# The cw1 weight pieces move from the shared w_raw ring to a ring of their own inside uT_hi and uT_lo

A Trainium2 kernel in raw Bass, reviewed for correctness before it was run.

## The reference

~~~python
import jax, jax.numpy as jnp
from jax import lax
import numpy as np
D_MODEL = 2048
BATCH = 1
SEQ = 256
DEPTH = 2
HEAD_DIM = 128
MLA_HEADS = 4
MLA_Q_LORA = 512
MLA_KV_LORA = 256
MLA_NOPE = 128
MLA_ROPE = 64
MLA_V = 128
FOX_HEADS = 4
NSA_HEADS = 8
NSA_KV_GROUPS = 2
NSA_GQA = NSA_HEADS // NSA_KV_GROUPS
NSA_CMP_LEN = 32
NSA_CMP_STRIDE = 16
NSA_CMP_HIDDEN = 512
NSA_SLC_BLOCK = 64
NSA_TOPK = 16
NSA_WINDOW = 512
NSA_SLC_Q_BLOCK = 64
W_MLA = MLA_HEADS * MLA_V
W_FOX = FOX_HEADS * HEAD_DIM
W_NSA = NSA_HEADS * HEAD_DIM
D_MIX = W_MLA + W_FOX + W_NSA
NSA_KV = NSA_KV_GROUPS * HEAD_DIM
IN_SPLITS = (MLA_Q_LORA, MLA_KV_LORA, MLA_ROPE,
             W_FOX, W_FOX, W_FOX, FOX_HEADS,
             W_NSA, NSA_KV, NSA_KV, NSA_KV, NSA_KV, NSA_KV, NSA_KV, 3 * NSA_HEADS)
IN_COLS = sum(IN_SPLITS)
Q_BLOCK = 128
ROPE_THETA = 500000.0
PARTIAL_ROT = HEAD_DIM // 4
D_FF = 4 * D_MODEL
MAX_POS_OFFSET = 1024
EPS = 1e-6
NEG = -1e30
BIG = 1e30
kernel_name = 'hybrid_mla_fox_nsa_block'
f32 = jnp.float32
def rms_norm(x, gain):
    x32 = x.astype(f32)
    y = x32 * lax.rsqrt(jnp.mean(x32 * x32, axis=-1, keepdims=True) + EPS)
    return (y * gain.astype(f32)).astype(x.dtype)
def rotary(x, positions, rot_dim):
    half = rot_dim // 2
    inv_freq = ROPE_THETA ** (-jnp.arange(half, dtype=f32) / half)
    ang = positions.astype(f32)[..., None] * inv_freq
    ang = ang.reshape(ang.shape[:2] + (1,) * (x.ndim - 3) + (half,))
    cos, sin = jnp.cos(ang), jnp.sin(ang)
    xf = x.astype(f32)
    x1, x2, rest = xf[..., :half], xf[..., half:rot_dim], xf[..., rot_dim:]
    out = jnp.concatenate([x1 * cos - x2 * sin, x2 * cos + x1 * sin, rest], axis=-1)
    return out.astype(x.dtype)
def causal_block_attention(q, k, v, scale, decay=None):
    B, S, H, Dk = q.shape
    nb = S // Q_BLOCK
    key_pos = jnp.arange(S)
    qb = q.reshape(B, nb, Q_BLOCK, H, Dk).swapaxes(0, 1)
    xs = (jnp.arange(nb), qb)
    if decay is not None:
        dk_all = decay.transpose(0, 2, 1)
        xs = xs + (decay.reshape(B, nb, Q_BLOCK, H).swapaxes(0, 1),)
    def block(args):
        i, q_blk = args[0], args[1]
        s = jnp.einsum('bqhd,bkhd->bhqk', q_blk, k).astype(f32) * scale
        if decay is not None:
            s = s + args[2].transpose(0, 2, 1)[..., None] - dk_all[:, :, None, :]
        qpos = i * Q_BLOCK + jnp.arange(Q_BLOCK)
        s = jnp.where(key_pos[None, :] <= qpos[:, None], s, NEG)
        p = jax.nn.softmax(s, axis=-1).astype(v.dtype)
        return jnp.einsum('bhqk,bkhd->bqhd', p, v)
    o = lax.map(block, xs)
    return o.swapaxes(0, 1).reshape(B, S, H, v.shape[-1])
def mla_mixer(cq, ckv, kr, positions, q_norm, w_uq, kv_norm, w_ukv):
    B, S, _ = cq.shape
    q = (rms_norm(cq, q_norm) @ w_uq).reshape(B, S, MLA_HEADS, MLA_NOPE + MLA_ROPE)
    kv = (rms_norm(ckv, kv_norm) @ w_ukv).reshape(B, S, MLA_HEADS, MLA_NOPE + MLA_V)
    q_rope = rotary(q[..., MLA_NOPE:], positions, MLA_ROPE)
    k_rope = rotary(kr, positions, MLA_ROPE)
    q_full = jnp.concatenate([q[..., :MLA_NOPE], q_rope], axis=-1)
    k_full = jnp.concatenate(
        [kv[..., :MLA_NOPE], jnp.broadcast_to(k_rope[:, :, None, :], (B, S, MLA_HEADS, MLA_ROPE))], axis=-1)
    o = causal_block_attention(q_full, k_full, kv[..., MLA_NOPE:], (MLA_NOPE + MLA_ROPE) ** -0.5)
    return o.reshape(B, S, W_MLA)
def fox_mixer(q, k, v, f_logit, b_f):
    B, S, _ = q.shape
    shp = (B, S, FOX_HEADS, HEAD_DIM)
    log_f = jax.nn.log_sigmoid(f_logit.astype(f32) + b_f.astype(f32))
    cum = lax.cumsum(log_f, axis=1)
    o = causal_block_attention(q.reshape(shp), k.reshape(shp), v.reshape(shp), HEAD_DIM ** -0.5, decay=cum)
    return o.reshape(B, S, W_FOX)
def nsa_compress(tok, pos_emb, w1, w2):
    B, S, G, D = tok.shape
    n_cmp = (S - NSA_CMP_LEN) // NSA_CMP_STRIDE + 1
    idx = np.arange(n_cmp)[:, None] * NSA_CMP_STRIDE + np.arange(NSA_CMP_LEN)[None, :]
    blk = tok[:, idx] + pos_emb[None, None, :, None, :]
    blk = blk.transpose(0, 1, 3, 2, 4).reshape(B, n_cmp, G, NSA_CMP_LEN * D)
    return jax.nn.gelu(blk @ w1) @ w2
def nsa_cmp_slc(q, k_cmp, v_cmp, k_slc, v_slc):
    B, S, G, Hg, D = q.shape
    n_cmp = k_cmp.shape[1]
    n_slc = S // NSA_SLC_BLOCK
    top_k = min(NSA_TOPK, n_slc)
    scale = D ** -0.5
    c_start = np.arange(n_cmp) * NSA_CMP_STRIDE
    cmp_end = jnp.asarray(c_start + NSA_CMP_LEN - 1)
    s_start = np.arange(n_slc) * NSA_SLC_BLOCK
    ov = np.minimum(c_start[:, None] + NSA_CMP_LEN, s_start[None, :] + NSA_SLC_BLOCK) - np.maximum(c_start[:, None], s_start[None, :])
    overlap = jnp.asarray((np.clip(ov, 0, None) / NSA_CMP_LEN).astype(np.float32))
    k_sb = k_slc.reshape(B, n_slc, NSA_SLC_BLOCK, G, D).transpose(0, 3, 1, 2, 4)
    v_sb = v_slc.reshape(B, n_slc, NSA_SLC_BLOCK, G, D).transpose(0, 3, 1, 2, 4)
    nq = S // NSA_SLC_Q_BLOCK
    qc = q.reshape(B, nq, NSA_SLC_Q_BLOCK, G, Hg, D).swapaxes(0, 1)
    b_ix = jnp.arange(B)[:, None, None, None]
    g_ix = jnp.arange(G)[None, :, None, None]
    j = jnp.arange(n_slc)
    def chunk(args):
        i, q_c = args
        t = i * NSA_SLC_Q_BLOCK + jnp.arange(NSA_SLC_Q_BLOCK)
        s = jnp.einsum('bqghd,bngd->bghqn', q_c, k_cmp).astype(f32) * scale
        valid = cmp_end[None, :] <= t[:, None]
        s = jnp.where(valid, s, NEG)
        p = jax.nn.softmax(s, axis=-1) * jnp.any(valid, axis=-1)[:, None].astype(f32)
        o_cmp = jnp.einsum('bghqn,bngd->bqghd', p.astype(v_cmp.dtype), v_cmp)
        imp = jnp.einsum('bghqn,nm->bgqm', p, overlap)
        cur = t // NSA_SLC_BLOCK
        forced = (j[None, :] == 0) | (j[None, :] == cur[:, None]) | (j[None, :] == cur[:, None] - 1)
        future = j[None, :] > cur[:, None]
        imp = jnp.where(forced, BIG, jnp.where(future, NEG, imp))
        _, sel = lax.top_k(imp, top_k)
        sel_ok = sel <= cur[None, None, :, None]
        k_g = k_sb[b_ix, g_ix, sel]
        v_g = v_sb[b_ix, g_ix, sel]
        tok = sel[..., None] * NSA_SLC_BLOCK + jnp.arange(NSA_SLC_BLOCK)
        m = (tok <= t[None, None, :, None, None]) & sel_ok[..., None]
        s2 = jnp.einsum('bqghd,bgqksd->bgqhks', q_c, k_g).astype(f32) * scale
        s2 = jnp.where(m[:, :, :, None], s2, NEG).reshape(B, G, NSA_SLC_Q_BLOCK, Hg, top_k * NSA_SLC_BLOCK)
        p2 = jax.nn.softmax(s2, axis=-1).astype(v_g.dtype).reshape(B, G, NSA_SLC_Q_BLOCK, Hg, top_k, NSA_SLC_BLOCK)
        o_slc = jnp.einsum('bgqhks,bgqksd->bqghd', p2, v_g)
        return o_cmp, o_slc
    o_cmp, o_slc = lax.map(chunk, (jnp.arange(nq), qc))
    return (o_cmp.swapaxes(0, 1).reshape(B, S, G, Hg, D),
            o_slc.swapaxes(0, 1).reshape(B, S, G, Hg, D))
def nsa_window(q, k, v):
    B, S, G, Hg, D = q.shape
    span = NSA_WINDOW + Q_BLOCK
    kp = jnp.pad(k, ((0, 0), (NSA_WINDOW, 0), (0, 0), (0, 0)))
    vp = jnp.pad(v, ((0, 0), (NSA_WINDOW, 0), (0, 0), (0, 0)))
    nb = S // Q_BLOCK
    qb = q.reshape(B, nb, Q_BLOCK, G, Hg, D).swapaxes(0, 1)
    def block(args):
        i, q_blk = args
        start = i * Q_BLOCK
        k_blk = lax.dynamic_slice_in_dim(kp, start, span, axis=1)
        v_blk = lax.dynamic_slice_in_dim(vp, start, span, axis=1)
        t = start + jnp.arange(Q_BLOCK)
        s_pos = start - NSA_WINDOW + jnp.arange(span)
        m = (s_pos[None, :] <= t[:, None]) & (t[:, None] - s_pos[None, :] < NSA_WINDOW) & (s_pos[None, :] >= 0)
        s = jnp.einsum('bqghd,bkgd->bghqk', q_blk, k_blk).astype(f32) * (D ** -0.5)
        s = jnp.where(m, s, NEG)
        p = jax.nn.softmax(s, axis=-1).astype(v_blk.dtype)
        return jnp.einsum('bghqk,bkgd->bqghd', p, v_blk)
    o = lax.map(block, (jnp.arange(nb), qb))
    return o.swapaxes(0, 1).reshape(B, S, G, Hg, D)
def nsa_mixer(q, kc, vc, ks, vs, kw, vw, gate_logit, positions, pos_k, pos_v, ck_w1, ck_w2, cv_w1, cv_w2):
    B, S, _ = q.shape
    kv_shape = (B, S, NSA_KV_GROUPS, HEAD_DIM)
    q = rotary(q.reshape(B, S, NSA_KV_GROUPS, NSA_GQA, HEAD_DIM), positions, PARTIAL_ROT)
    kc = rotary(kc.reshape(kv_shape), positions, PARTIAL_ROT)
    ks = rotary(ks.reshape(kv_shape), positions, PARTIAL_ROT)
    kw = rotary(kw.reshape(kv_shape), positions, PARTIAL_ROT)
    k_cmp = nsa_compress(kc, pos_k, ck_w1, ck_w2)
    v_cmp = nsa_compress(vc.reshape(kv_shape), pos_v, cv_w1, cv_w2)
    o_cmp, o_slc = nsa_cmp_slc(q, k_cmp, v_cmp, ks, vs.reshape(kv_shape))
    o_win = nsa_window(q, kw, vw.reshape(kv_shape))
    g = jax.nn.sigmoid(gate_logit.astype(f32)).reshape(B, S, NSA_KV_GROUPS, NSA_GQA, 3).astype(q.dtype)
    o = g[..., 0:1] * o_cmp + g[..., 1:2] * o_slc + g[..., 2:3] * o_win
    return o.reshape(B, S, W_NSA)
def hybrid_layer(x, c_act, positions, ada_w, ada_b, norm_mix, norm_mlp, w_in, fox_b_f,
                 mla_q_norm, mla_w_uq, mla_kv_norm, mla_w_ukv,
                 nsa_pos_k, nsa_pos_v, nsa_cmp_k_w1, nsa_cmp_k_w2, nsa_cmp_v_w1, nsa_cmp_v_w2,
                 out_norm, w_out, mlp_w1, mlp_w2):
    mod = c_act @ ada_w + ada_b
    sh_a, sc_a, gt_a, sh_m, sc_m, gt_m = jnp.split(mod[:, None, :], 6, axis=-1)
    h = rms_norm(x, norm_mix) * (1.0 + sc_a) + sh_a
    split_points = np.cumsum(IN_SPLITS)[:-1].tolist()
    (cq, ckv, kr, fq, fk, fv, ff,
     nq, nkc, nvc, nks, nvs, nkw, nvw, ng) = jnp.split(h @ w_in, split_points, axis=-1)
    o_mla = mla_mixer(cq, ckv, kr, positions, mla_q_norm, mla_w_uq, mla_kv_norm, mla_w_ukv)
    o_fox = fox_mixer(fq, fk, fv, ff, fox_b_f)
    o_nsa = nsa_mixer(nq, nkc, nvc, nks, nvs, nkw, nvw, ng, positions,
                      nsa_pos_k, nsa_pos_v, nsa_cmp_k_w1, nsa_cmp_k_w2, nsa_cmp_v_w1, nsa_cmp_v_w2)
    g_mla, g_fox, g_nsa = jnp.split(out_norm, [W_MLA, W_MLA + W_FOX])
    o = jnp.concatenate([rms_norm(o_mla, g_mla), rms_norm(o_fox, g_fox), rms_norm(o_nsa, g_nsa)], axis=-1)
    x = x + gt_a * (o @ w_out)
    h = rms_norm(x, norm_mlp) * (1.0 + sc_m) + sh_m
    u = jnp.square(jax.nn.relu(h @ mlp_w1))
    return x + gt_m * (u @ mlp_w2)
def setup_inputs(seed: int = 0) -> dict:
    key = jax.random.key(seed)
    ks = iter(jax.random.split(key, 32))
    def dense(shape, fan_in, s=1.0):
        return jax.random.normal(next(ks), shape, f32) * (s * fan_in ** -0.5)
    def gain(shape):
        return 1.0 + 0.02 * jax.random.normal(next(ks), shape, f32)
    L = DEPTH
    x = jax.random.normal(next(ks), (BATCH, SEQ, D_MODEL), f32)
    c = jax.random.normal(next(ks), (BATCH, D_MODEL), f32)
    positions = (jax.random.randint(next(ks), (BATCH, 1), 0, MAX_POS_OFFSET, dtype=jnp.int32)
                 + jnp.arange(SEQ, dtype=jnp.int32)[None, :])
    return {
        'x': x,
        'c': c,
        'positions': positions,
        'ada_w': dense((L, D_MODEL, 6 * D_MODEL), D_MODEL),
        'ada_b': 0.02 * jax.random.normal(next(ks), (L, 6 * D_MODEL), f32),
        'norm_mix': gain((L, D_MODEL)),
        'norm_mlp': gain((L, D_MODEL)),
        'w_in': dense((L, D_MODEL, IN_COLS), D_MODEL),
        'fox_b_f': jax.random.uniform(next(ks), (L, FOX_HEADS), f32, minval=1.0, maxval=4.0),
        'mla_q_norm': gain((L, MLA_Q_LORA)),
        'mla_w_uq': dense((L, MLA_Q_LORA, MLA_HEADS * (MLA_NOPE + MLA_ROPE)), MLA_Q_LORA),
        'mla_kv_norm': gain((L, MLA_KV_LORA)),
        'mla_w_ukv': dense((L, MLA_KV_LORA, MLA_HEADS * (MLA_NOPE + MLA_V)), MLA_KV_LORA),
        'nsa_pos_k': 0.1 * jax.random.normal(next(ks), (L, NSA_CMP_LEN, HEAD_DIM), f32),
        'nsa_pos_v': 0.1 * jax.random.normal(next(ks), (L, NSA_CMP_LEN, HEAD_DIM), f32),
        'nsa_cmp_k_w1': dense((L, NSA_CMP_LEN * HEAD_DIM, NSA_CMP_HIDDEN), NSA_CMP_LEN * HEAD_DIM),
        'nsa_cmp_k_w2': dense((L, NSA_CMP_HIDDEN, HEAD_DIM), NSA_CMP_HIDDEN),
        'nsa_cmp_v_w1': dense((L, NSA_CMP_LEN * HEAD_DIM, NSA_CMP_HIDDEN), NSA_CMP_LEN * HEAD_DIM),
        'nsa_cmp_v_w2': dense((L, NSA_CMP_HIDDEN, HEAD_DIM), NSA_CMP_HIDDEN),
        'out_norm': gain((L, D_MIX)),
        'w_out': dense((L, D_MIX, D_MODEL), D_MIX),
        'mlp_w1': dense((L, D_MODEL, D_FF), D_MODEL),
        'mlp_w2': dense((L, D_FF, D_MODEL), D_FF),
        'final_norm': gain((D_MODEL,)),
    }
def reference(x, c, positions, ada_w, ada_b, norm_mix, norm_mlp, w_in, fox_b_f,
              mla_q_norm, mla_w_uq, mla_kv_norm, mla_w_ukv,
              nsa_pos_k, nsa_pos_v, nsa_cmp_k_w1, nsa_cmp_k_w2, nsa_cmp_v_w1, nsa_cmp_v_w2,
              out_norm, w_out, mlp_w1, mlp_w2, final_norm):
    c_act = jax.nn.silu(c)
    for l in range(DEPTH):
        x = hybrid_layer(x, c_act, positions, ada_w[l], ada_b[l], norm_mix[l], norm_mlp[l], w_in[l], fox_b_f[l],
                         mla_q_norm[l], mla_w_uq[l], mla_kv_norm[l], mla_w_ukv[l],
                         nsa_pos_k[l], nsa_pos_v[l], nsa_cmp_k_w1[l], nsa_cmp_k_w2[l],
                         nsa_cmp_v_w1[l], nsa_cmp_v_w2[l],
                         out_norm[l], w_out[l], mlp_w1[l], mlp_w2[l])
    return rms_norm(x, final_norm)
_drawn_inputs = setup_inputs
def setup_inputs(seed=0):
    import zlib
    import numpy as np
    out = dict(_drawn_inputs(seed))
    spreads = {}
    factors = {'norm_mix': 4.883,
     'norm_mlp': 2.987,
     'mla_q_norm': 8.0,
     'mla_kv_norm': 8.0,
     'nsa_pos_k': 8.0,
     'nsa_pos_v': 2.841,
     'out_norm': 4.41,
     'final_norm': 2.807}
    for name, (base, spread) in spreads.items():
        noise = np.random.default_rng([zlib.crc32(name.encode()), seed]).standard_normal(out[name].shape)
        drawn = base * np.exp(spread * noise) if base else spread * noise
        out[name] = __import__('jax').numpy.asarray(drawn.astype(out[name].dtype))
    for name, factor in factors.items():
        out[name] = (out[name] * factor).astype(out[name].dtype)
    return out
~~~

## The kernel before

This version passed the check below.

Parts that the change does not touch are left out, as marked.

~~~python
import numpy as np
from contextlib import ExitStack
import concourse.bass as bass
from concourse import mybir
F32 = mybir.dt.float32
F32R = mybir.dt.float32r
I32 = mybir.dt.int32
ALU = mybir.AluOpType
ACT = mybir.ActivationFunctionType
AX = mybir.AxisListType
P = 128
D = 2048
SEQ = 256
LAYERS = 2
KT = D // P
FF = 4 * D
EPS = 1e-6
NEG = -1e30
MLA_SCALE = (128 + 64) ** -0.5
HEAD_SCALE = 128 ** -0.5
THETA = 500000.0
TWO_PI = 2 * np.pi
CHUNKS = {
# ... lines 24 to 31 left out
ORDER = []
# ... lines 33 to 42 left out
CLUSTER = 2
CLUSTER_LAST = {}
# ... lines 45 to 49 left out
FRONT = len(ORDER)
assert FRONT == 158 and ORDER.count("cw1") == 32, FRONT
OUT_KT = [0, 2, 8, 10, 12, 14, 4, 6]
OUT_SPLIT = {0: "omla0", 2: "omla1", 4: "ofox0", 6: "ofox1", 8: "onsa0", 10: "onsa1", 12: "onsa2", 14: "onsa3"}
SUPERS = 4
MLP_LEN = SUPERS * 64
LAYER = FRONT + MLP_LEN
RING, RAW = 4, 7
ALL = LAYERS * LAYER
# ... lines 59 to 65 left out
PIECES = []
# ... lines 67 to 72 left out
SPLIT_PIECES = [Q for Q, (l, chunk, p) in enumerate(PIECES) if chunk != "cw1"]
LO_NO = {Q: i for i, Q in enumerate(SPLIT_PIECES)}
def acc_of(chunk):
    return CHUNKS[chunk][3] if type(chunk) is str else (8 * chunk[0] + chunk[1] + 1) % 3
LAST_PIECE, ACC_USE = {}, {}
# ... lines 78 to 83 left out
UNITS = [("mla", h) for h in range(4)] + [("slc", 7), ("win", 7)] + \
        [("slc", 0), ("slc", 1), ("slc", 2), ("win", 0), ("win", 1), ("win", 2)] + \
        [("slc", h) for h in range(3, 7)] + [("win", h) for h in range(3, 7)] + [("fox", h) for h in range(4)]
NU = len(UNITS)
UNIT_NO = {u: i for i, u in enumerate(UNITS)}
SLOTS = [0, 1, 2, 3, 4, 5, None, None] + list(range(6, 20)) + [None, None] + list(range(20, 24)) + [None, None]
SLOT_AT = [62, 65, 68, 71, 74, 77, 80, 83] + [95, 97, 99, 101, 103, 105, 109, 110, 112, 113, 114, 115, 117, 118] + \
          [120, 121] + [128, 129, 131, 133, 135, 137]
assert len(SLOTS) == len(SLOT_AT)
NQ_T = {0: "nqa0", 1: "nqa0", 2: "nqa1", 3: "nqb0", 4: "nqb0", 5: "nqb1", 6: "nqb1", 7: "nq7"}
PE_PRE, PE_POST, SIDE = {}, {}, {}
T_NO, T_BANK = {}, {}
ADA_BLOCKS = []
def side(Q, step, prio):
    SIDE.setdefault(Q, []).append((prio, len(SIDE[Q]), step))
def t_step(l, at, name, side_at, bank=0, prio=2, pre=False):
    (PE_PRE if pre else PE_POST).setdefault(at, []).append(("T", l, name))
    T_BANK[l, name] = bank
# ... lines 102 to 131 left out
for l in range(LAYERS):
    F = l * LAYER
    M = F + FRONT
# ... lines 135 to 268 left out
BORDERS = [FRONT, LAYER, LAYER + FRONT, ALL]
HALF_NO = {(0, "wo3"): 1, (0, (SUPERS - 1, 7)): 2, (1, "wo3"): 3, (1, (SUPERS - 1, 7)): 4}
PACKS = 2
T_COUNT = [PACKS, 0]
moved = {}
for Q in sorted(PE_POST):
    last = Q - Q % LAYER + CLUSTER_LAST.get(Q % LAYER, Q % LAYER)
    moved[last] = moved.get(last, []) + PE_POST[Q]
PE_POST = moved
for Q in range(ALL):
    for kind, l, name in PE_PRE.get(Q, []) + PE_POST.get(Q, []):
        if kind == "slot" or kind == "T" and name == "csc" or kind == "csc" and name:
            continue
        name = "csc" if kind == "csc" else name
        T_NO[l, name] = T_COUNT[T_BANK[l, name]]
        T_COUNT[T_BANK[l, name]] += 1
SPLIT_KINDS = ("n1_", "n2_", "cq0", "cq1", "ckv0", "ofox", "omla", "onsa", "u0_", "u1_", "u2_", "u3_")
SPLIT_NO, X_NO, RESIDUALS = {}, {}, 0
TILE_ORDER, DVE_ORDER, x_count = [], [], 0
for Q in range(ALL + 4):
    if Q < ALL:
        DVE_ORDER.append(("lo", Q))
    for step in SIDE.get(Q, []):
        if step[0] == "T" and step[2].startswith(SPLIT_KINDS):
            SPLIT_NO[step[1], step[2]] = len(SPLIT_NO)
            if step[2][:3] in ("n1_", "n2_") and step[2][3] in "ab":
                SPLIT_NO[step[1], step[2] + "2"] = len(SPLIT_NO)
        elif step[0] == "resid":
            x_count += 1
            X_NO[step[1], step[2]] = x_count
            if len(step) == 5:
                X_NO[step[1], step[2], step[4]] = x_count
        elif step[0] == "ada":
            DVE_ORDER.append(("ada", step[1]))
DVE_ORDER = [("ada", n) for n in range(16)] + DVE_ORDER
assert [n for k, n in DVE_ORDER if k == "ada"] == list(range(16 * len(ADA_BLOCKS))), "tiles out of order"
TILES = 16 * len(ADA_BLOCKS)
FIRST_RING = 8
FIRST_TILES = 64
BLOCK_NO = {b: i for i, b in enumerate(ADA_BLOCKS)}
def ada_of(l, name):
    if name[:4] == "next":
        return BLOCK_NO[1, name[4], int(name[5])]
    if name[:3] == "ada":
        return BLOCK_NO[l, name[3], int(name[4])]
    return BLOCK_NO[l, "H", int(name[3]) // 2]
COLUMNS_NO = {}
for la, kind, b in ADA_BLOCKS:
    if kind in "AM":
        COLUMNS_NO[la, "1" if kind == "A" else "2", b] = len(COLUMNS_NO) + 1
ADA_LAST = {}
for (l, name) in T_NO:
    if name[:3] in ("ada", "nex", "gtm"):
        blk_no = ada_of(l, name)
        if name[:3] != "gtm" or name[3] in "13":
            ADA_LAST[blk_no] = (l, name)
assert len(ADA_LAST) == len(ADA_BLOCKS)
DVE_AT = {e: i for i, e in enumerate(DVE_ORDER)}
LOADS = []
IN_RING = [e for e in DVE_ORDER if e[0] == "lo" or e[1] >= FIRST_TILES]
RING_NO = {e: i for i, e in enumerate(IN_RING)}
free = -1
for i, (what, n) in enumerate(IN_RING):
    if i >= RAW:
        free = max(free, DVE_AT[IN_RING[i - RAW]])
    if what == "lo" and n < 24:
        free = max(free, DVE_AT["lo", n - 5] if n >= 5 else DVE_AT["ada", 8 + n])
    LOADS.append((free, DVE_AT[what, n], "w" if what == "lo" else "ada", n))
for n in range(FIRST_TILES):
    LOADS.append((DVE_AT["ada", n - FIRST_RING] if n >= FIRST_RING else -1, DVE_AT["ada", n], "ada", n))
LOADS.sort()
Y_SLOT, Y_NO, Y_BEFORE = {}, {}, {}
y_count, y_last = [0, 0], [None, None]
for l in range(LAYERS):
    names = ["n1y0" if l == 0 else "n1y0a", "n1y1", "n1y2", "n1y3"] + ["cq", "ckv", "kc", "vc", "uq0", "uq1", "kv0", "vs", "kv1", "nqa", "nqb",
                                             "fq", "fk"]
    for i, name in enumerate(names + ["n2y0a", "n2y1", "n2y2", "n2y3"] + [(s, j) for s in range(SUPERS) for j in range(4)]):
        slot = i % 2 if i < len(names) else (i - len(names)) % 2
        Y_SLOT[l, name], Y_NO[l, name], Y_BEFORE[l, name] = slot, y_count[slot], y_last[slot]
        y_count[slot] += 1
        y_last[slot] = (l, name)
        if type(name) is str and name[3:] == "0a":
            second = name[:3] + "0b"
            Y_SLOT[l, second], Y_NO[l, second], Y_BEFORE[l, second] = slot, y_count[slot], None
            y_count[slot] += 1
            y_last[slot] = (l, second)
Y_LAST_T = {"cq": "cq1", "ckv": "kr", "kc": "kcT", "vc": "ks", "uq0": "uq0r", "uq1": "uq1r", "vs": "kw", "kv0": "k0",
            "kv1": "k1", "nqa": "nqa1", "nqb": "nqb1", "fq": "fq1", "fk": "fk1"}
Y_LAST_SPLIT = {"cq": "cq1", "ckv": "ckv0"}
for j in range(4):
    for n in ("n1", "n2"):
        Y_LAST_T[f"{n}y{j}"] = f"{n}_{2 * j + 1}"
        Y_LAST_SPLIT[f"{n}y{j}"] = f"{n}_{2 * j + 1}"
        Y_LAST_T[f"{n}y0b"], Y_LAST_SPLIT[f"{n}y0b"] = f"{n}_b", f"{n}_b2"
RMS = [(0, "n1", None)]
for l in range(LAYERS):
    RMS += [(l, name, None) for name in ("cq", "ckv", "omla", "onsa", "ofox")]
    RMS += [(l, "n2", 0), (l, "n2", 1), (l + 1, "n1", 0), (l + 1, "n1", 1)]
GAINS = 54
G_MIX, G_MLP, G_OUT, G_Q, G_KV = 0, 16, 32, 48, 52
def trunk(nc, x, c, positions, inv_freq, ada_w, ada_b, norm_mix, norm_mlp, w_in, fox_b_f, mla_q_norm, mla_w_uq,
          mla_kv_norm, mla_w_ukv, nsa_pos_k, nsa_pos_v, cmp_k_w1, cmp_k_w2, cmp_v_w1, cmp_v_w2,
          out_norm, w_out, mlp_w1, mlp_w2, final_norm, out):
    with ExitStack() as ctx:
        def sb(name, shape, dt=F32):
            return ctx.enter_context(nc.sbuf_tensor(name, shape, dt))
        def sem(name):
            return ctx.enter_context(nc.semaphore(name))
        X = sb("X", [P, 2, D])
        hT_hi, hT_lo = sb("hT_hi", [P, KT, SEQ], F32R), sb("hT_lo", [P, KT, SEQ], F32R)
        uT_hi, uT_lo = sb("uT_hi", [P, KT, SEQ], F32R), sb("uT_lo", [P, KT, SEQ], F32R)
        w_raw = sb("w_raw", [P, RAW, 2, 512])
        w_hi, w_lo = sb("w_hi", [P, RING, 2, 512], F32R), sb("w_lo", [P, RING, 2, 512], F32R)
        ada_acc = sb("ada_acc", [P, 1024])
        ybuf = sb("ybuf", [P, 2, 2, 512])
        arena = sb("arena", [P, 12544])
        ident, ones, causal = sb("ident", [P, P]), sb("ones", [P, P]), sb("causal", [P, P])
        gcols = sb("gcols", [P, LAYERS * GAINS + KT])
        bcols = sb("bcols", [P, LAYERS, 96])
        posT = sb("posT", [P, LAYERS, 2, 32])
        ada_A, ada_M = sb("ada_A", [P, 2, 16]), sb("ada_M", [P, 2, 16])
        scale_A, scale_M, gate_cols = sb("scale_A", [P, KT]), sb("scale_M", [P, KT]), sb("gate_cols", [P, KT])
        silu_c = sb("silu_c", [P, KT])
        cos, sin = sb("cos", [P, 2, 32]), sb("sin", [P, 2, 32])
        rope_a, rope_b = sb("rope_a", [P, P]), sb("rope_b", [P, P])
        halves = sb("halves", [P, 2])
        fbias = sb("fbias", [P, LAYERS, 4])
        cmask = sb("cmask", [P, 2, 16])
        any_ok = sb("any_ok", [P, 2])
        Rsel = sb("Rsel", [32, P])
        I2 = sb("I2", [P, 32])
        bmask = sb("bmask", [P, 8])
        small = sb("small", [P, 176])
# ... lines 402 to 414 left out
        SS = {name: small[:, 152 + 2 * i:154 + 2 * i] for i, name in enumerate(("cq", "ckv", "omla", "onsa", "ofox"))}
        def area(at, n):
            return arena[:, at:at + n]
        MQ, O_MLA = area(0, 1024).rearrange("p (h t) -> p h t", h=4), area(0, 1024).rearrange("p (h m n) -> p h m n", h=4, m=2)
        MQR, MKR = (area(at, 512).rearrange("p (a t) -> p a t", a=2) for at in (1024, 5888))
# ... lines 420 to 422 left out
        MK = area(1792, 1024).rearrange("p (h t) -> p h t", h=4)
        hpre, hid = area(1792, 512), area(2304, 128).rearrange("p (j r) -> p j r", j=4)
        hx, ht, kcmp = area(2432, 128), area(2560, 128), area(2688, 32)
        FK = area(1792, 1024).rearrange("p (h t) -> p h t", h=4)
        MV = area(2816, 1024).rearrange("p (m n) -> p m n", m=2)
        VBD = area(2816, 1024).rearrange("p (h n) -> p h n", h=8)
        FV = area(2816, 1024).rearrange("p (m n) -> p m n", m=2)
        GTM = area(1792, 2048)
        KS, KW = (area(3840 + 512 * i, 512).rearrange("p (g t) -> p g t", g=2) for i in range(2))
        VS, VW = (area(4864 + 512 * i, 512).rearrange("p (m n) -> p m n", m=2) for i in range(2))
        junk_o = [area(3840, 1024), area(4864, 1024)]
        decay_k = [area(4352 + 1024 * (hh // 2) + 256 * (hh % 2), 256) for hh in range(4)]
        NQ = area(5888, 2048).rearrange("p (h t) -> p h t", h=8)
        GTA, FNB = area(5888, 2048), area(5888, 2048)
        blk = [area(at, 1024).rearrange("p (l r) -> p l r", l=32) for at in (6400, 7936)]
        ONSA = area(7936, 2048).rearrange("p (h m n) -> p h m n", h=8, m=2)
        ONSA_T = area(7936, 2048).rearrange("p (h t) -> p h t", h=8)
        Pb, PTb = (area(9984 + 768 * i, 768).rearrange("p (u n) -> p u n", u=2) for i in range(2))
        junk = [area(9984, 512), area(10496, 512)]
        cw2 = [area(11520 + 512 * j, 512).rearrange("p (j n) -> p j n", j=4) for j in range(2)]
        FQ, O_FOX = area(11520, 1024).rearrange("p (h t) -> p h t", h=4), area(11520, 1024).rearrange("p (h m n) -> p h m n", h=4, m=2)
        first_raw = area(0, FIRST_RING * 1024).rearrange("p (r n) -> p r n", r=FIRST_RING)
        rows = ybuf[:, :, :, :].rearrange("p b m n -> p (b m) n")[:, :, 0:P]
        c_rows = ybuf[0:KT, 0, 0, P:2 * P]
        pair = ctx.enter_context(nc.psum_tensor("pair", [P, 2, 512], F32))
        acc = [ctx.enter_context(nc.psum_tensor(f"acc{i}", [P, 2, 512], F32)) for i in range(2)] + [pair]
        bank_S = pair[:, 0, :].rearrange("p (a t) -> p a t", a=4)
        bank_PT = pair[:, 1, :].rearrange("p (a t) -> p a t", a=4)
        bank_T = ctx.enter_context(nc.psum_tensor("bank_T", [P, 2, SEQ], F32))
        bank_O = ctx.enter_context(nc.psum_tensor("bank_O", [P, 2, SEQ], F32))
        BANKS = [bank_T, bank_O]
        FLAT = [b[:, :, :].rearrange("p a t -> p (a t)") for b in BANKS]
        packed, c_landed, loaded, consts, x_landed = sem("packed"), sem("c_landed"), sem("loaded"), sem("consts"), sem("x_landed")
        raw_landed = [sem(f"raw_landed{i}") for i in range(RAW)]
        hi_done, lo_done, piece_used = sem("hi_done"), sem("lo_done"), sem("piece_used")
        acc_free = [sem(f"acc_free{i}") for i in range(3)]
        first_landed = [sem(f"first_landed{i}") for i in range(FIRST_RING)]
        ada_used = sem("ada_used")
        t_full, t_free = [sem("t_full"), sem("o_full")], [sem("t_free"), sem("o_free")]
        y_full = [sem("y_full0"), sem("y_full1")]
        v_hi, split_done, first_pair = sem("v_hi"), sem("split_done"), sem("first_pair")
        x_done, x_squared = sem("x_done"), sem("x_squared")
        sumsq, meansq, rstd_done = sem("sumsq"), sem("meansq"), sem("rstd_done")
        s_scores, s_max, s_exp = sem("s_scores"), sem("s_max"), sem("s_exp")
        s_pt, s_ptev, s_pv, s_oev = sem("s_pt"), sem("s_ptev"), sem("s_pv"), sem("s_oev")
        fz, fe, fl, fmin, decay_done = sem("fz"), sem("fe"), sem("fl"), sem("fmin"), sem("decay_done")
        gate_in, gate_e = sem("gate_in"), sem("gate_e")
        gelu_in, gelu_t, hid_done, hpre_done = sem("gelu_in"), sem("gelu_t"), sem("hid_done"), sem("hpre_done")
        cmp_x, cmp_e, cmp_p = sem("cmp_x"), sem("cmp_e"), sem("cmp_p")
        cw2_landed, bias_landed, fn_landed = sem("cw2_landed"), sem("bias_landed"), sem("fn_landed")
        diag_done = sem("diag_done")
        o_ready, out_act, out_dve, stored = sem("o_ready"), sem("out_act"), sem("out_dve"), sem("stored")
        half_done, gain_done = sem("half_done"), sem("gain_done")
        dve_own, pool_own, tri_done = sem("dve_own"), sem("pool_own"), sem("tri_done")
        columns_done = sem("columns_done")
        silu_e, ang_ready, trig_done = sem("silu_e"), sem("ang_ready"), sem("trig_done")
        w_rows = {"w_in": w_in, "uq": mla_w_uq, "ukv": mla_w_ukv, "w_out": w_out}
        x_dram = x.rearrange("a (m p) d -> p (a m) d", p=P)
# ... lines 481 to 504 left out
            m = "ab".index(name[3])
            return ybuf[:, Y_SLOT[l, f"{name[:2]}y0{name[3]}"], m, :].rearrange("p (k t) -> p k t", k=4)
        def gains(l, at, n):
            return gcols[:, l * GAINS + at:l * GAINS + at + n]
        def unit(l, u):
            return l * NU + u + 1
        def free_y(eng, l, name):
            before = Y_BEFORE[l, name]
            if before is not None and before[0] == l and before[1] in Y_LAST_T:
                eng.wait_ge(*t_is_full(l, Y_LAST_T[before[1]]))
                if before[1] in Y_LAST_SPLIT:
                    eng.wait_ge(split_done, split_value(l, Y_LAST_SPLIT[before[1]]))
        block = ctx.enter_context(nc.Block())
        @block.sync
        def _(sp):
            def slot_free(what, n):
                i = RING_NO[what, n]
                if i >= RAW:
                    before, k = IN_RING[i - RAW]
                    if before == "ada":
                        sp.wait_ge(ada_used, k + 1)
                    elif k in LO_NO:
                        sp.wait_ge(lo_done, LO_NO[k] + 1)
                    else:
                        sp.wait_ge(piece_used, k + 1)
                return i % RAW
            def load_piece(Q):
                l, chunk, p = PIECES[Q]
                if type(chunk) is not str:
                    s, ch = chunk
                    if ch < 4:
                        src = mlp_w1[l, 256 * p:256 * p + 256, s * D + 512 * ch:s * D + 512 * ch + 512]
                    else:
                        src = mlp_w2[l, s * D + 256 * p:s * D + 256 * p + 256, 512 * (ch - 4):512 * (ch - 4) + 512]
                    n = 512
                elif chunk == "cw1":
                    w1, n = (cmp_k_w1, cmp_v_w1)[p // 16], 512
                    src = w1[l, 256 * (p % 16):256 * (p % 16) + 256, :]
                else:
                    w, c0, n, a_ = CHUNKS[chunk]
                    row = P * OUT_KT[p] if w == "w_out" else 256 * p
                    src = w_rows[w][l, row:row + 256, c0:c0 + n]
                at = slot_free("lo", Q)
                sp.dma_start(w_raw[:, at, :, 0:n], src.rearrange("(k p) n -> p k n", p=P)
                             ).then_inc(raw_landed[at], 16)
            def load_ada(n):
                l, kind, b = ADA_BLOCKS[n // KT]
                w = ada_w[l, P * (n % KT):P * (n % KT) + P, :]
                if kind in "AM":
                    part = 0 if kind == "A" else 3
                    src = w.rearrange("r (s d) -> r s d", s=6)[:, part:part + 2, 512 * b:512 * b + 512]
                else:
                    part = 2 if kind == "G" else 5
                    src = w[:, part * D + 1024 * b:part * D + 1024 * b + 1024].rearrange("r (s d) -> r s d", s=2)
                if n < FIRST_TILES:
                    if n >= FIRST_RING:
                        sp.wait_ge(ada_used, n - FIRST_RING + 1)
                    sp.dma_start(first_raw[:, n % FIRST_RING, :].rearrange("p (s d) -> p s d", s=2), src
                                 ).then_inc(first_landed[n % FIRST_RING], 16)
                else:
                    at = slot_free("ada", n)
                    sp.dma_start(w_raw[:, at, :, :], src).then_inc(raw_landed[at], 16)
            for free, needed, what, n in LOADS:
                if what == "w":
                    load_piece(n)
                else:
                    load_ada(n)
            for m in range(2):
                for j in (2, 0, 1, 3):
                    sp.wait_ge(out_act if j < 2 else out_dve, 2 * m + j % 2 + 1)
                    sp.dma_start(out_dram[:, m, 512 * j:512 * j + 512], X[:, m, 512 * j:512 * j + 512]).then_inc(stored, 16)
            sp.wait_ge(stored, 128)
        @block.gpsimd
        def _(pool):
# ... lines 579 to 625 left out
        def _(act):
# ... lines 627 to 641 left out
            def hi(Q, n):
                i, at = RING_NO["lo", Q], LO_NO[Q]
                act.wait_ge(raw_landed[i % RAW], 16 * (i // RAW + 1))
                if at >= RING:
                    act.wait_ge(piece_used, SPLIT_PIECES[at - RING] + 1)
                a.activation(w_hi[:, at % RING, :, 0:n], w_raw[:, i % RAW, :, 0:n], ACT.Copy).then_inc(hi_done, 1)
            def x_squares(k, j, halves=(0, 1)):
                if k:
# ... lines 650 to 658 left out
            def split_hi(l, name, v, dst, scales, shifts=None):
                bank, free = T_BANK[l, name], t_free[T_BANK[l, name]]
                act.wait_ge(*t_is_full(l, name))
                for k in range(2):
                    if shifts is None:
                        ins = a.activation(v[:, k, :], BANKS[bank][:, k, :], ACT.Copy, scale=scales[:, k:k + 1])
                    else:
                        ins = a.activation(v[:, k, :], BANKS[bank][:, k, :], ACT.Identity, scale=scales[:, k:k + 1],
                                           bias=shifts[:, k:k + 1])
                ins.then_inc(free, 1)
                act.wait_ge(*t_is_free(l, name))
                a.activation(dst, v, ACT.Copy).then_inc(v_hi, 1)
            def split_hi_quarter(l, name):
# ... lines 672 to 678 left out
                for half in range(2):
# ... lines 680 to 682 left out
                    if half:
                        ins.then_inc(free, 1)
                        act.wait_ge(*t_is_free(l, name))
                    else:
# ... lines 687 to 764 left out
            def relu(l, s, j):
                act.wait_ge(piece_used, chunk_done(l, (s, j)))
                if j == 0 and s:
                    act.wait_ge(x_done, X_NO[l, (s - 1, 7)])
# ... lines 769 to 788 left out
            def evac(l, name):
                a_ = acc[acc_of(name)]
                if name == "fv":
                    act.wait_ge(*t_is_full(l, "co3"))
                    act.wait_ge(piece_used, chunk_done(l, name))
                    a.activation(FV, a_[:, :, :], ACT.Copy).then_inc(acc_free[acc_of(name)], 1)
                elif name in ("cq", "ckv", "kc", "vc", "nqb"):
                    n = CHUNKS[name][2]
                    y = y_slot(l, name)
                    free_y(act, l, name)
                    act.wait_ge(piece_used, chunk_done(l, name))
                    a.activation(y[:, :, 0:n], a_[:, :, 0:n], ACT.Copy).then_inc(acc_free[acc_of(name)], 1)
                    if name in ("cq", "ckv"):
# ... lines 802 to 804 left out
                elif name in ("uq0", "uq1"):
                    y = y_slot(l, name)
                    free_y(act, l, name)
                    act.wait_ge(piece_used, chunk_done(l, name))
                    src = a_[:, :, 0:384].rearrange("p m (h d) -> p m h d", h=2)
                    a.activation(y[:, :, 0:256].rearrange("p m (h d) -> p m h d", h=2), src[:, :, :, 0:128], ACT.Copy)
                    a.activation(y[:, :, 256:384].rearrange("p m (h d) -> p m h d", h=2), src[:, :, :, 128:192], ACT.Copy
                                 ).then_inc(acc_free[acc_of(name)], 1)
                elif name in ("kv0", "kv1"):
                    j, y = int(name[-1]), y_slot(l, name)
                    free_y(act, l, name)
                    act.wait_ge(piece_used, chunk_done(l, name))
                    src = a_[:, :, :].rearrange("p m (h d) -> p m h d", h=2)
                    a.activation(y[:, :, 0:256].rearrange("p m (h d) -> p m h d", h=2), src[:, :, :, 0:128], ACT.Copy)
                    a.activation(MV[:, :, 256 * j:256 * j + 256].rearrange("p m (h d) -> p m h d", h=2),
                                 src[:, :, :, 128:256], ACT.Copy).then_inc(y_full[Y_SLOT[l, name]], 1)
                    act.wait_ge(*y_value(l, name))
                    act.sem_inc(acc_free[acc_of(name)], 1)
                elif name == "vs":
                    y = y_slot(l, name)
                    free_y(act, l, name)
                    act.wait_ge(piece_used, chunk_done(l, name))
                    a.activation(VS, a_[:, :, 0:256], ACT.Copy)
                    a.activation(y[:, :, 0:256], a_[:, :, 256:512], ACT.Copy).then_inc(acc_free[acc_of(name)], 1)
                elif name in ("fq", "fk"):
                    y = y_slot(l, name)
                    free_y(act, l, name)
                    act.wait_ge(piece_used, chunk_done(l, name))
                    a.activation(y, a_[:, :, :], ACT.Copy).then_inc(y_full[Y_SLOT[l, name]], 1)
                    act.wait_ge(*y_value(l, name))
# ... lines 835 to 850 left out
            def hidden(l, j):
                act.wait_ge(piece_used, cw1_done(l, j))
                if j:
                    act.wait_ge(*t_is_full(l, "hid0"))
                    a.activation(hpre, acc[1][:, 1, :], ACT.Copy).then_inc(acc_free[1], 1)
                else:
                    a.activation(hpre, acc[1][:, 0, :], ACT.Copy).then_inc(hpre_done, 1)
            def cw1_done(l, j):
                at = [Q for Q in range(l * LAYER, l * LAYER + FRONT) if PIECES[Q][1] == "cw1"]
# ... lines 860 to 945 left out
        def _(dve):
# ... lines 947 to 959 left out
            dve.wait_ge(t_full[0], 1)
            v.tensor_copy(gcols[:, LAYERS * GAINS:], FLAT[0][:, 0:KT]).then_inc(t_free[0], 1)
            dve.wait_ge(silu_e, 1)
            link(v.tensor_scalar_add(silu_c[:], silu_c[:], 1.0))
# ... lines 964 to 972 left out
            def angles():
# ... lines 974 to 981 left out
                MAGIC = 1.5 * 2 ** 23
# ... lines 983 to 1001 left out
            def ada_tile(n):
# ... lines 1003 to 1006 left out
                else:
                    i = RING_NO["ada", n]
                    raw = w_raw[:, i % RAW, :, :].rearrange("p k n -> p (k n)")
                    dve.wait_ge(raw_landed[i % RAW], 16 * (i // RAW + 1))
                if kt == 0:
                    if n:
                        dve.wait_ge(ada_used, n)
                        dve.wait_ge(*t_is_full(*ADA_LAST[n // KT - 1]))
                    ins = v.tensor_scalar(ada_acc[:], raw, silu_c[:, 0:1], None, ALU.mult)
                else:
# ... lines 1017 to 1069 left out
            def fill(l, which, j, half=None):
# ... lines 1071 to 1075 left out
                ins.then_inc(y_full[Y_SLOT[l, name]], 1)
            def lo(Q, n):
                at = LO_NO[Q]
                dve.wait_ge(hi_done, at + 1)
# ... lines 1080 to 1102 left out
            def evac(l, name):
# ... lines 1104 to 1133 left out
                if name in ("uq0", "uq1"):
# ... lines 1135 to 1140 left out
                    return
                dve.wait_ge(piece_used, chunk_done(l, name))
                if y is not None:
                    free_y(dve, l, name)
# ... lines 1145 to 1157 left out
            def residual(l, chunk, j, m=None):
# ... lines 1159 to 1169 left out
                else:
                    dve.wait_ge(piece_used, chunk_done(l, chunk))
                if m is None:
                    tmp, xs = ybuf[:, 0], X[:, :, 512 * j:512 * j + 512]
# ... lines 1174 to 1179 left out
                else:
                    ins.then_inc(free, 1)
                    dve.wait_ge(*acc_out(l, chunk))
                v.tensor_tensor(xs, xs, tmp, ALU.add).then_inc(x_done, 1)
# ... lines 1184 to 1377 left out
        def _(pe):
            pe.wait_ge(consts, 1)
            pe.wait_ge(c_landed, 16)
            pe.transpose(FLAT[0][:, 0:KT], c_rows, ident[0:KT, 0:KT]).then_inc(t_full[0], 1)
            pe.wait_ge(packed, 16 * 8 * LAYERS)
            pe.wait_ge(t_free[0], 1)
# ... lines 1384 to 1404 left out
            Y_SOURCE = {"nqa0": ("nqa", (0, 128)), "nqa1": ("nqa", (256,)), "fq0": ("fq", (0, 128)),
# ... lines 1406 to 1412 left out
            def t_in(l, name):
# ... lines 1414 to 1436 left out
                else:
                    bank, flat_, full = t_begin(l, name)
                    if name[:3] in ("ada", "nex"):
                        pe.wait_ge(ada_used, KT * ada_of(l, name) + KT)
                        if name[-1] in "ab":
                            c0 = 512 * "ab".index(name[-1])
# ... lines 1443 to 1450 left out
                    elif name[:3] == "gtm":
                        half = int(name[3]) % 2
                        pe.wait_ge(ada_used, KT * ada_of(l, name) + KT)
                        mm = pe.matmul(flat_, ones[:], ada_acc[:, 512 * half:512 * half + 512], start=True, stop=True)
                    elif name == "cum":
# ... lines 1456 to 1460 left out
                    elif name in ("hid0", "hid1"):
                        if name == "hid0":
                            pe.wait_ge(hpre_done, l + 1)
                        else:
                            pe.wait_ge(*acc_out(l, "cw1"))
                        for j in range(4):
                            mm = pe.matmul(flat_[:, 32 * j:32 * j + 32], hpre[:, P * j:P * j + P], I2[:], start=True, stop=True)
# ... lines 1468 to 1486 left out
                    mm.then_inc(full, 1)
            def compressed_scores(l, part):
                bank, flat_, full = t_begin(l, "csc") if part == 0 else (bank_T, FLAT[0], t_full[0])
                if part == 0:
                    pe.wait_ge(t_free[0], t_no(l, "nqb1") + 1)
                for h in ((0, 1, 2), (3, 4, 5), (6, 7))[part]:
                    for m in range(2):
                        o = 128 * m + 16 * h
                        mm = pe.matmul(flat_[:, o:o + 16], NQ[:, h, P * m:P * m + P],
                                       kcmp[:, 16 * (h // 4):16 * (h // 4) + 16], start=True, stop=True)
                if part == 2:
                    mm.then_inc(full, 1)
            def product(Q, halves=(0, 1)):
                l, chunk, p = PIECES[Q]
                a_ = acc[acc_of(chunk)]
                st_hi, st_lo, n, kt, first, last = hT_hi, hT_lo, 512, 2 * p, p == 0, p == 7
                if p == 0 and halves[0] == 0 and ACC_USE[l, chunk]:
                    pe.wait_ge(acc_free[acc_of(chunk)], ACC_USE[l, chunk])
                if type(chunk) is not str:
                    s, ch = chunk
                    if ch == 0 and s == 0:
                        pe.wait_ge(split_done, split_value(l, f"n2_{p}" if p > 1 else f"n2_{'ab'[halves[0]]}" + "2" * p))
                    if ch >= 4:
# ... lines 1510 to 1512 left out
                else:
                    w, c0, n, x_ = CHUNKS[chunk]
                    if chunk == "cq":
                        pe.wait_ge(split_done, split_value(l, f"n1_{p}" if p > 1 or l == 0 else f"n1_{'ab'[halves[0]]}" + "2" * p))
                    elif w == "uq":
                        st_hi, st_lo, last = uT_hi, uT_lo, p == 1
                        pe.wait_ge(split_done, split_value(l, f"cq{p}"))
                    elif w == "ukv":
                        st_hi, st_lo, kt, last = uT_hi, uT_lo, 4, True
                        pe.wait_ge(split_done, split_value(l, "ckv0"))
                    elif w == "w_out":
                        kt = OUT_KT[p]
                        if chunk in ("wo0", "wo1"):
                            pe.wait_ge(split_done, split_value(l, OUT_SPLIT[kt]))
                at = LO_NO[Q]
                pe.wait_ge(lo_done, at + 1)
                for k in range(2):
                    wh, wl = w_hi[:, at % RING, k, 0:n], w_lo[:, at % RING, k, 0:n]
                    for m in halves:
                        tok = slice(P * m, P * m + P)
                        o = a_[:, m, 0:n]
                        pe.matmul(o, st_hi[:, kt + k, tok], wh, start=first and k == 0, stop=False)
                        pe.matmul(o, st_lo[:, kt + k, tok], wh, start=False, stop=False)
                        mm = pe.matmul(o, st_hi[:, kt + k, tok], wl, start=False, stop=last and k == 1)
                if 1 in halves:
                    mm.then_inc(piece_used, 1)
                elif Q + 1 in BORDERS:
                    mm.then_inc(half_done, 1)
            def compress(Q):
                l, chunk, p = PIECES[Q]
                j = p // 16
                if p == 0:
                    pe.wait_ge(acc_free[1], ACC_USE[l, chunk])
                if p % 16 == 0:
                    pe.wait_ge(*t_is_free(l, ("kcT", "vcT")[j]))
                if p % CLUSTER == 0:
                    for piece in range(Q, Q + CLUSTER):
                        n = RING_NO["lo", piece]
                        pe.wait_ge(raw_landed[n % RAW], 16 * (n // RAW + 1))
                i = RING_NO["lo", Q]
                for k in range(2):
                    kt = (p % 16) * 2 + k
                    part = 32 * (kt % 4)
                    mm = pe.matmul(acc[1][part:part + 32, j, :], blk[j][:, kt, :], w_raw[:, i % RAW, k, :],
                                   start=kt < 4, stop=kt >= 28)
                mm.then_inc(piece_used, 1)
            def scores(l, u):
                kind, h = UNITS[u]
                if u:
                    pe.wait_ge(s_exp, unit(l, u - 1))
                else:
                    pe.wait_ge(*acc_out(l, "kv1"))
                parts = {"mla": (f"uq{h // 2}r", f"k{h // 2}"), "fox": (f"fq{h // 2}", f"fk{h // 2}", "cum"),
                         "slc": (NQ_T[h], "ks"), "win": (NQ_T[h], "kw")}[kind]
                pe.wait_ge(t_free[0], max(t_no(l, t) for t in parts) + 1)
                if kind == "fox":
                    pe.wait_ge(decay_done, l + 1)
                for m in range(2):
                    qt = slice(P * m, P * m + P)
                    keys = P * (m + 1)
                    o = bank_S[:, 0, :] if m == 0 else bank_S[:, 1:3, :].rearrange("p a t -> p (a t)")
                    if kind == "fox":
                        pe.matmul(o, FQ[:, h, qt], FK[:, h, 0:keys], start=True, stop=False)
                        mm = pe.matmul(o, cum[:, qt], decay_k[h][:, 0:keys], start=False, stop=True)
                    elif kind == "mla":
                        pe.matmul(o, MQ[:, h, qt], MK[:, h, 0:keys], start=True, stop=False)
                        mm = pe.matmul(o, MQR[:, h // 2, qt], MKR[:, h % 2, 0:keys], start=False, stop=True)
                    else:
                        k_ = KS if kind == "slc" else KW
# ... lines 1582 to 1590 left out
            def values(l, u):
# ... lines 1592 to 1599 left out
                pe.matmul(bank_O[:, 0, 0:P], pt[:, 0:P], v0, start=True, stop=True)
                pe.matmul(bank_O[:, 1, 0:P], pt[:, P:2 * P], v0, start=True, stop=False)
                pe.matmul(bank_O[:, 1, 0:P], pt[:, 2 * P:3 * P], v1, start=False, stop=True).then_inc(s_pv, 1)
            def slot(l, s):
                if s >= 2 and SLOTS[s - 2] is not None:
                    values(l, SLOTS[s - 2])
                if SLOTS[s] is not None:
                    scores(l, SLOTS[s])
                if s >= 1 and SLOTS[s - 1] is not None:
                    probs_t(l, SLOTS[s - 1])
            def then(Q):
# ... lines 1611 to 1637 left out
_INS = ["x", "c", "positions", "inv_freq", "ada_w", "ada_b", "norm_mix", "norm_mlp", "w_in", "fox_b_f", "mla_q_norm",
        "mla_w_uq", "mla_kv_norm", "mla_w_ukv", "nsa_pos_k", "nsa_pos_v", "nsa_cmp_k_w1", "nsa_cmp_k_w2",
        "nsa_cmp_v_w1", "nsa_cmp_v_w2", "out_norm", "w_out", "mlp_w1", "mlp_w2", "final_norm"]
def kernel(**inputs):
# ... lines 1642 to 1646 left out
    for name in _INS:
        a = freq if name == "inv_freq" else np.ascontiguousarray(inputs[name])
        arrays[f"in_{name}"] = a
        args.append(nc.dram_tensor(f"in_{name}", a.shape, mybir.dt.from_np(a.dtype), kind="ExternalInput").ap())
    args.append(nc.dram_tensor("result", (1, SEQ, D), F32, kind="ExternalOutput").ap())
# ... lines 1652 to 1655 left out
~~~

## The change

The 64 cw1 pieces, which go to the matmul as raw fp32 without a hi/lo split, stop taking slots of the seven-deep `w_raw` ring. They get four slots, `cw1_raw`, laid over k-tiles 6 to 13 of `uT_hi` and `uT_lo`, which the front of a layer leaves idle because only cq and ckv are held there. Each slot has its own landing semaphore, and `LOADS` places each cw1 load a little after the piece that frees its slot. The main ring then carries only split pieces and ada tiles, so weights can be prefetched deeper with no extra SBUF.

~~~diff
--- before.py
+++ after.py
@@ -324,17 +324,24 @@
             ADA_LAST[blk_no] = (l, name)
 assert len(ADA_LAST) == len(ADA_BLOCKS)
 DVE_AT = {e: i for i, e in enumerate(DVE_ORDER)}
 LOADS = []
-IN_RING = [e for e in DVE_ORDER if e[0] == "lo" or e[1] >= FIRST_TILES]
+CW1 = [Q for Q, (l, chunk, p) in enumerate(PIECES) if chunk == "cw1"]
+CW1_NO = {Q: i for i, Q in enumerate(CW1)}
+CW1_RING, CW1_LEAD = 4, 3
+IN_RING = [e for e in DVE_ORDER if e[0] == "lo" and e[1] in LO_NO or e[0] == "ada" and e[1] >= FIRST_TILES]
 RING_NO = {e: i for i, e in enumerate(IN_RING)}
 free = -1
 for i, (what, n) in enumerate(IN_RING):
     if i >= RAW:
         free = max(free, DVE_AT[IN_RING[i - RAW]])
     if what == "lo" and n < 24:
         free = max(free, DVE_AT["lo", n - 5] if n >= 5 else DVE_AT["ada", 8 + n])
     LOADS.append((free, DVE_AT[what, n], "w" if what == "lo" else "ada", n))
+for i, Q in enumerate(CW1):
+    after_ = CW1[i - CW1_RING] if i >= CW1_RING else Q - 12
+    free = DVE_AT["lo", next(q for q in range(after_ + CW1_LEAD, ALL) if q in LO_NO)]
+    LOADS.append((free, DVE_AT["lo", Q], "w", Q))
 for n in range(FIRST_TILES):
     LOADS.append((DVE_AT["ada", n - FIRST_RING] if n >= FIRST_RING else -1, DVE_AT["ada", n], "ada", n))
 LOADS.sort()
 Y_SLOT, Y_NO, Y_BEFORE = {}, {}, {}
@@ -376,8 +383,11 @@
             return ctx.enter_context(nc.semaphore(name))
         X = sb("X", [P, 2, D])
         hT_hi, hT_lo = sb("hT_hi", [P, KT, SEQ], F32R), sb("hT_lo", [P, KT, SEQ], F32R)
         uT_hi, uT_lo = sb("uT_hi", [P, KT, SEQ], F32R), sb("uT_lo", [P, KT, SEQ], F32R)
+        uT_at = [nc.sbuf_base - 4 * KT * SEQ * n for n in (2, 1)]
+        cw1_raw = [nc.alloc_sbuf_tensor_at(f"cw1_raw{i}", [P, 2, 512], F32, offset=uT_at[i // 2] + 4 * SEQ * (6 + 4 * (i % 2)))
+                   for i in range(CW1_RING)]
         w_raw = sb("w_raw", [P, RAW, 2, 512])
         w_hi, w_lo = sb("w_hi", [P, RING, 2, 512], F32R), sb("w_lo", [P, RING, 2, 512], F32R)
         ada_acc = sb("ada_acc", [P, 1024])
         ybuf = sb("ybuf", [P, 2, 2, 512])
@@ -453,8 +463,9 @@
         BANKS = [bank_T, bank_O]
         FLAT = [b[:, :, :].rearrange("p a t -> p (a t)") for b in BANKS]
         packed, c_landed, loaded, consts, x_landed = sem("packed"), sem("c_landed"), sem("loaded"), sem("consts"), sem("x_landed")
         raw_landed = [sem(f"raw_landed{i}") for i in range(RAW)]
+        cw1_landed = [sem(f"cw1_landed{i}") for i in range(CW1_RING)]
         hi_done, lo_done, piece_used = sem("hi_done"), sem("lo_done"), sem("piece_used")
         acc_free = [sem(f"acc_free{i}") for i in range(3)]
         first_landed = [sem(f"first_landed{i}") for i in range(FIRST_RING)]
         ada_used = sem("ada_used")
@@ -522,12 +533,10 @@
                 if i >= RAW:
                     before, k = IN_RING[i - RAW]
                     if before == "ada":
                         sp.wait_ge(ada_used, k + 1)
-                    elif k in LO_NO:
+                    else:
                         sp.wait_ge(lo_done, LO_NO[k] + 1)
-                    else:
-                        sp.wait_ge(piece_used, k + 1)
                 return i % RAW
             def load_piece(Q):
                 l, chunk, p = PIECES[Q]
                 if type(chunk) is not str:
@@ -539,8 +548,16 @@
                     n = 512
                 elif chunk == "cw1":
                     w1, n = (cmp_k_w1, cmp_v_w1)[p // 16], 512
                     src = w1[l, 256 * (p % 16):256 * (p % 16) + 256, :]
+                    i = CW1_NO[Q]
+                    if i >= CW1_RING:
+                        sp.wait_ge(piece_used, CW1[i - CW1_RING] + 1)
+                    if False:
+                        sp.wait_ge(piece_used, l * LAYER)
+                    sp.dma_start(cw1_raw[i % CW1_RING][:, :, :], src.rearrange("(k p) n -> p k n", p=P)
+                                 ).then_inc(cw1_landed[i % CW1_RING], 16)
+                    return
                 else:
                     w, c0, n, a_ = CHUNKS[chunk]
                     row = P * OUT_KT[p] if w == "w_out" else 256 * p
                     src = w_rows[w][l, row:row + 256, c0:c0 + n]
@@ -1546,15 +1563,15 @@
                 if p % 16 == 0:
                     pe.wait_ge(*t_is_free(l, ("kcT", "vcT")[j]))
                 if p % CLUSTER == 0:
                     for piece in range(Q, Q + CLUSTER):
-                        n = RING_NO["lo", piece]
-                        pe.wait_ge(raw_landed[n % RAW], 16 * (n // RAW + 1))
-                i = RING_NO["lo", Q]
+                        n = CW1_NO[piece]
+                        pe.wait_ge(cw1_landed[n % CW1_RING], 16 * (n // CW1_RING + 1))
+                i = CW1_NO[Q]
                 for k in range(2):
                     kt = (p % 16) * 2 + k
                     part = 32 * (kt % 4)
-                    mm = pe.matmul(acc[1][part:part + 32, j, :], blk[j][:, kt, :], w_raw[:, i % RAW, k, :],
+                    mm = pe.matmul(acc[1][part:part + 32, j, :], blk[j][:, kt, :], cw1_raw[i % CW1_RING][:, k, :],
                                    start=kt < 4, stop=kt >= 28)
                 mm.then_inc(piece_used, 1)
             def scores(l, u):
                 kind, h = UNITS[u]
~~~

## The check

The check is the build for the chip, then a run in the instruction-level simulator with its race detector on. The run must end, and the outputs must be finite and agree with the reference within bounds. The ways it can end:

A. it passes
B. a data race: two accesses to the same memory (SBUF, PSUM or DRAM) that nothing orders, a PSUM bank conflict among them
C. a semaphore race: a wait that different increments can meet, or an increment or clear that is not ordered with a wait and can change what the wait sees
D. deadlock or hang: instructions wait on each other for ever, whether the build finds the cycle, the simulator stops, or the run times out
E. NaN or inf turns up in an output or on the way
F. wrong values: finite, but they differ from the reference by more than the check allows
G. a read of memory that was never written or still holds another tile's data, or an access out of bounds
H. the build refuses the kernel: no space, an operand or instruction that the hardware rules do not allow, or a check of the builder such as low-precision accumulation
I. the chip stops the program with an error

## The review, before the run

**Placement.** `uT_hi` and `uT_lo` take 16·256·4 = 16384 bytes per partition each. With `nc.sbuf_base` read just after both are allocated, `uT_at` gives their two starts. A slot is 2·512·4 = 4096 bytes, or four k-tiles of 1024 bytes. The slots are therefore k-tiles 6–9 and 10–13 of each tensor. In the front, `uq` reads k-tiles 0–3 and `ukv` reads 4–5, so there is no overlap. `w_out` keeps the default `hT`. The MLP's second product reads all 16 k-tiles of uT, which the `u*_` splits write.

**Slot reuse within a layer.** The load of cw1 number i waits for `piece_used >= CW1[i - CW1_RING] + 1`, and `compress` raises `piece_used` on the last matmul of a piece. This is sound.

**Landing counts.** Slot n%4 gets 16 per load, and PE waits for `16 * (n // CW1_RING + 1)`. Number 32 needs 144, the ninth load of slot 0. Each load on a slot follows the PE wait for the previous one, so no two in-flight DMAs share a semaphore. This is sound.

**SP order.** A blocked cw1 load needs PE to reach CW1[i-4]. Every ring load needed by then has a `free` below its own DVE position, so it sorts earlier. Ties are broken by `needed`. The cluster partner's cw1 load also sorts earlier. No cycle was found.

**Main ring.** `IN_RING` now holds only pieces in `LO_NO` and ada tiles from 64 on, so the shortened `slot_free` with a plain `else` on `lo_done` is right. `hi` and `lo` index only split pieces.

**Dtype and space.** The matmul operands stay F32 as before.

**The layer border, least trusted.** `CW1` has 64 entries, 32 per layer. `after_ = CW1[i - CW1_RING] if i >= CW1_RING else Q - 12` uses Q - 12 only for layer 0's first four. For i = 32..35, layer 1's first four, `after_` is CW1[28..31], all in layer 0's front. Their `free` is therefore the DVE position of a layer 0 piece about three places later.

SP issues these four loads in the middle of layer 0, and their only wait is `piece_used >= CW1[28..31] + 1`. The wait that names the border, `sp.wait_ge(piece_used, l * LAYER)`, sits under `if False:` and is never emitted. At this place in SP's order it would hang anyway, because SP still has layer 0's later weights to load.

The four DMAs thus write uT k-tiles 6–13 while layer 0 still has its MLP ahead (pieces 158 to 413). There, four supers of split code write those k-tiles and PE reads them. The only waiter on these landings is `compress` in layer 1, on `cw1_landed[...] >= 144`. ACT and DVE wait on `t_full`, `t_free`, `v_hi`, `piece_used` and similar, not on `cw1_landed`.

No wait on `cw1_landed` therefore orders the DMA write before the split writes to uT. Later loads on the same SP queue may not help: the Trainium skill's page on DMA bandwidth and descriptors says completion is not FIFO per issuing engine.

Even if the DMA lands long before, the MLP overwrites the weights. Layer 1's `compress` would then pass its wait and multiply by `u` values from layer 0. Wrong values would follow if the detector stayed silent, but the detector should meet the first MLP split write well before any output is compared.

**Layer 0's own cw1 reads against its MLP writes.** PE reads the last cw1 slot before the transposes the splits wait for, so these are ordered.

A 3, B 80, C 2, D 4, E 1, F 7, G 1, H 2, I 0.

Forecast: B

## The result

The version read memory that it had not written, or went out of bounds.

~~~text
RuntimeError: Attempt to read data for sbuf tensor cw1_raw0_49 (id: 11) accessed memory that's potentially conflicting with
  - uT_hi (line 381, 
~~~

## The repair

A later version passed the same check. Against the failing version:

~~~diff
--- before.py
+++ after.py
@@ -332,19 +332,19 @@
 RING_NO = {e: i for i, e in enumerate(IN_RING)}
 free = -1
 for i, (what, n) in enumerate(IN_RING):
     if i >= RAW:
         free = max(free, DVE_AT[IN_RING[i - RAW]])
     if what == "lo" and n < 24:
         free = max(free, DVE_AT["lo", n - 5] if n >= 5 else DVE_AT["ada", 8 + n])
     LOADS.append((free, DVE_AT[what, n], "w" if what == "lo" else "ada", n))
 for i, Q in enumerate(CW1):
-    after_ = CW1[i - CW1_RING] if i >= CW1_RING else Q - 12
+    after_ = CW1[i - CW1_RING] if PIECES[Q][2] >= CW1_RING else Q - 12
     free = DVE_AT["lo", next(q for q in range(after_ + CW1_LEAD, ALL) if q in LO_NO)]
     LOADS.append((free, DVE_AT["lo", Q], "w", Q))
 for n in range(FIRST_TILES):
     LOADS.append((DVE_AT["ada", n - FIRST_RING] if n >= FIRST_RING else -1, DVE_AT["ada", n], "ada", n))
 LOADS.sort()
 Y_SLOT, Y_NO, Y_BEFORE = {}, {}, {}
 y_count, y_last = [0, 0], [None, None]
 for l in range(LAYERS):
     names = ["n1y0" if l == 0 else "n1y0a", "n1y1", "n1y2", "n1y3"] + ["cq", "ckv", "kc", "vc", "uq0", "uq1", "kv0", "vs", "kv1", "nqa", "nqb",
@@ -546,19 +546,19 @@
                     else:
                         src = mlp_w2[l, s * D + 256 * p:s * D + 256 * p + 256, 512 * (ch - 4):512 * (ch - 4) + 512]
                     n = 512
                 elif chunk == "cw1":
                     w1, n = (cmp_k_w1, cmp_v_w1)[p // 16], 512
                     src = w1[l, 256 * (p % 16):256 * (p % 16) + 256, :]
                     i = CW1_NO[Q]
                     if i >= CW1_RING:
                         sp.wait_ge(piece_used, CW1[i - CW1_RING] + 1)
-                    if False:
+                    if l and p < CW1_RING:
                         sp.wait_ge(piece_used, l * LAYER)
                     sp.dma_start(cw1_raw[i % CW1_RING][:, :, :], src.rearrange("(k p) n -> p k n", p=P)
                                  ).then_inc(cw1_landed[i % CW1_RING], 16)
                     return
                 else:
                     w, c0, n, a_ = CHUNKS[chunk]
                     row = P * OUT_KT[p] if w == "w_out" else 256 * p
                     src = w_rows[w][l, row:row + 256, c0:c0 + n]
                 at = slot_free("lo", Q)
~~~

## Which parts matter

Each of these was run through the same check:

- only the part of the repair at lines 341 to 341 (from `after_ = CW1[i - CW1_RING] if i >= CW1_RING else Q - 12`) of the failing version: passed the check
- only the part of the repair at lines 555 to 555 (from `if False:`) of the failing version: deadlocked ("DeadlockException: Deadlock detected! / simulate(): machine quiescent with 17 timeline(s) still parked — deadlock: /   core 0 I-12152: parked on SemWait { wait: SyncWait { sync_type: semaphore, id: 147, ant_name: Some("s_exp"), wait_mode: sem_ge_imm, wait_value: Some(9), wait_reg: None }, receive_overhead_ns: 12 }")

## Why

**The lines.** `CW1` numbers all 64 cw1 pieces through both layers, 32 per layer. The schedule line `after_ = CW1[i - CW1_RING] if i >= CW1_RING else Q - 12` tests that global number. The `Q - 12` branch is therefore taken only by numbers 0 to 3. Numbers 32 to 35, the first four of layer 1, take `CW1[28]` to `CW1[31]`, which lie in layer 0's front. Their loads sort into SP's list a few pieces after those, in layer 0.

Nothing there holds them back until layer 0's MLP is done. `sp.wait_ge(piece_used, CW1[i - CW1_RING] + 1)` asks only that the slot's last cw1 reader in layer 0 be done. The border wait stands under `if False:` and is never emitted.

**The order of events.**
1. SP loads number 32 into slot 32 % 4 = 0 during layer 0. Slot 0 is k-tiles 6 to 9 of `uT_hi`.
2. Layer 0 still has its MLP ahead, pieces 158 to 413, which uses `uT_hi`. A write through `uT_hi` takes those bytes over.
3. In layer 1, `compress` waits for `cw1_landed[0]` to reach 16 · (32 // 4 + 1) = 144. That early load already supplies the count, so the wait passes.
4. The matmul reads slot 0 through `cw1_raw0`, and the simulator refuses the bytes as now belonging to `uT_hi`.

The message names `cw1_raw0` and `uT_hi`, which fits the first cw1 read of layer 1. Number 36, the next in that slot, is loaded only after number 32 is used.

**The repair.** The changed test `PIECES[Q][2] >= CW1_RING` looks at the number within the layer. It gives the old result for every piece except numbers 32 to 35, which now take `Q - 12`, twelve pieces before their own use. Run alone, this line passed. That isolates the fault to those four loads, and it moves them rather than hiding the message.

The line `if l and p < CW1_RING:` emits a wait for `piece_used` of 414, the whole of layer 0. Run alone, it deadlocked. With the old schedule, SP meets that wait in the middle of layer 0, while the loads of later layer 0 pieces stand behind it in SP's own order. PE cannot raise `piece_used` to 414 without those pieces. The printed waiter is on `s_exp` reaching 9, which is `unit(0, 8)`, so the stall falls in layer 0. SP's own park is not among the printed text.

With both lines the wait is met in layer 1 and states the border outright. The run with line 341 alone shows that the check does not need it.

**Not settled.** With line 341 alone, the order against layer 0's last uses of uT must come from waits of earlier entries in SP's list. Working that through needs `ORDER`, which is left out. No race between the early DMA and the MLP writes was reported before the refused read. The runs do not say why.

## On a chip

Yes. The code shows layer 1's first four cw1 slots being loaded before layer 0's MLP reuses those bytes of uT, with a landing wait that is already satisfied, so PE would most likely multiply by layer 0's MLP data and give wrong compressed keys with no error. This rests on the code; no chip run is shown.

## The review in hindsight

The review found the cause: numbers 32 to 35 are scheduled in layer 0, the border wait is dead, and layer 1's `compress` passes its wait on overwritten bytes. It also said the border wait would hang at that place, and the run of that part alone deadlocked. The letter was wrong: B forecast, G given.

One step that went wrong is "the detector should meet the first MLP split write well before any output is compared", together with "Wrong values would follow if the detector stayed silent". It compared a race only with wrong output. The third outcome was left at 1 although the code shows it: `alloc_sbuf_tensor_at` makes `cw1_raw0` a separate tensor over `uT_hi`'s bytes, so a write through one name followed by a read through the other is a read of data that belongs to another tensor. The review had already described exactly that sequence and did not ask what the simulator does at that read; why no race was reported first is not settled.

## What to carry to other kernels

When a buffer is laid over another tensor that is idle for part of each layer, check the first trips of every layer after the first, because a test on a global count such as `i >= CW1_RING` covers only the very first trip. Ask of each such load what the other tensor still does between the load and its read; a landing count can show that data arrived, not that it is still there. A missing wait and a wrong place in an in-order queue are separate faults: here the wait added at the old place deadlocked, and moving the load alone passed the check, so the order it then rests on still has to be found in other waits. Where two tensor names share bytes, weigh a refused read beside a race and wrong values.
